# A change to a kernel

A Trainium2 kernel in raw Bass. Each change is traced through the code before it is run; then its result is given, and at the end why.

## The inputs

From the reference program:

~~~python
D_MODEL = 1024
BATCH = 1
SEQ = 512
DEPTH = 1
DEC_BATCH = 8
DEC_SEQ = 16
PAST_LEN = 256
CHUNK = 64
Q_BLOCK = 128
N_HEADS = 8
QK_HEAD_DIM = 64
V_HEAD_DIM = 2 * QK_HEAD_DIM
ATTN_WIDTH = N_HEADS * V_HEAD_DIM
D_RNN = 1024
N_RNN_BLOCKS = 8
RNN_BLOCK = D_RNN // N_RNN_BLOCKS
CONV_WIDTH = 4
RG_C = 8.0
N_GROUPS = 4
EXPERTS_PER_GROUP = 4
N_EXPERTS = N_GROUPS * EXPERTS_PER_GROUP
TOP_K_IN_GROUP = 2
D_EXPERT = 512
N_BRANCHES = 2
EPS = 1e-6
Q_COLS = N_HEADS * 2 * QK_HEAD_DIM
K_COLS = N_HEADS * 2 * QK_HEAD_DIM
V_COLS = ATTN_WIDTH
IN_WIDTH = Q_COLS + K_COLS + V_COLS + 2 * D_RNN + N_BRANCHES * D_MODEL
kernel_name = 'hybrid_diffattn_rglru_hmoe_stream_step'
~~~

The reference program's inputs, by name, type and shape:

~~~text
x_prompt: float32 [1, 512, 1024]
x_sample: float32 [8, 16, 1024]
cache_k: float32 [1, 8, 256, 8, 2, 64]
cache_v: float32 [1, 8, 256, 8, 128]
state_conv: float32 [1, 8, 3, 1024]
state_rnn: float32 [1, 8, 1024]
norm1_g: float32 [1, 1024]
w_in: float32 [1, 1024, 7168]
lambda_q1: float32 [1, 64]
lambda_k1: float32 [1, 64]
lambda_q2: float32 [1, 64]
lambda_k2: float32 [1, 64]
subln_g: float32 [1, 128]
w_attn_proj: float32 [1, 1024, 1024]
conv_w: float32 [1, 4, 1024]
conv_b: float32 [1, 1024]
w_rg_a: float32 [1, 8, 128, 128]
b_rg_a: float32 [1, 1024]
w_rg_i: float32 [1, 8, 128, 128]
b_rg_i: float32 [1, 1024]
rg_lambda: float32 [1, 1024]
w_rnn_proj: float32 [1, 1024, 1024]
b_gate: float32 [1, 2048]
w_out: float32 [1, 1024, 1024]
norm2_g: float32 [1, 1024]
w_group: float32 [1, 1024, 4]
b_group: float32 [1, 4]
w_router: float32 [1, 1024, 16]
b_router: float32 [1, 16]
w1: float32 [1, 16, 1024, 512]
w3: float32 [1, 16, 1024, 512]
w2: float32 [1, 16, 512, 1024]
final_norm_g: float32 [1024]
~~~

## The kernel

This version passes the check below. Parts that the changes do not touch are left out, as marked.

~~~python
from contextlib import ExitStack
import numpy as np
import concourse.bass as bass
from concourse import mybir
F32 = mybir.dt.float32
I32 = mybir.dt.int32
F32R = mybir.dt.float32r
ACT = mybir.ActivationFunctionType
ALU = mybir.AluOpType
AX = mybir.AxisListType
P = 128
D = 1024
KT = D // P
# ... lines 14 to 22 left out
FE = 512
# ... lines 24 to 63 left out
class Chain:
    def __init__(self, eng, sem, start=0):
        self.eng, self.sem, self.base, self.n = eng, sem, start, 0
    def at(self, base):
        self.base, self.n = base, 0
    def __call__(self, ins):
        self.n += 1
        ins.then_inc(self.sem, 1)
        self.eng.wait_ge(self.sem, self.base + self.n)
def build(nc, A, O):
    top = ExitStack()
    with top:
        def sb(name, shape, dt=F32, ctx=top):
            return ctx.enter_context(nc.sbuf_tensor(name, shape, dt))
        def sem(name):
            return top.enter_context(nc.semaphore(name))
# ... lines 80 to 89 left out
        xn2_d = nc.dram_tensor("xn2_scratch", (TOK, D), F32, kind="Internal").ap()
        y_d = nc.dram_tensor("block_outputs", ((NBLK + 1) * P, D), F32, kind="Internal").ap()
        xp = A["x_prompt"].rearrange("b (t p) d -> p (b t) d", p=P)
        xs = A["x_sample"].rearrange("b s d -> (b s) d")
        on = sb("on", [P, H, NQ, DV])
        mid = ExitStack()
        xh = sb("xh", [P, KT, TOK], F32R, ctx=mid)
        xl = sb("xl", [P, KT, TOK], F32R, ctx=mid)
        early = ExitStack()
        def sbe(name, shape, dt=F32):
            return early.enter_context(nc.sbuf_tensor(name, shape, dt, side="right"))
        raw = [sbe(f"raw{i}", [P, KT, P]) for i in range(2)]
        wh = sbe("wh", [P, KT, 5, P], F32R)
        wl = sbe("wl", [P, KT, 5, P], F32R)
        zcol = sbe("zcol", [P, 1])
        raw_in = [sem(f"raw_in{i}") for i in range(2)]
        highs, split, zcol_set = sem("highs"), sem("split"), sem("zcol_set")
        Q, K, V, XR, GR = range(5)
        ORDER = ((K, 0), (V, 0), (Q, 0), (XR, 0), (GR, 0), (K, 1), (V, 1), (Q, 1))
        EARLY = 3
        w_cols = A["w_in"][0].rearrange("(k p) n -> p k n", p=P)
        def need(eng, s, n):
            if not (isinstance(n, int) and n <= 0):
                eng.wait_ge(s, n)
        def load_tile(eng, n_static, n, j, h):
            refill(eng, raw_in[n_static % 2], split, n - 1)
            eng.dma_start(raw[n_static % 2][:, :, :], w_cols[:, :, j * D:][:, :, bass.ds(h * P, P)]) \
                .then_inc(raw_in[n_static % 2], 16)
        def refill(eng, arrived, s, n):
            if not isinstance(n, int):
                n = nc.snap(n)
                eng.wait_ge(arrived, 16)
            need(eng, s, n)
        def split_tile(pool, n_static, n, c, j):
            r = raw[n_static % 2]
            pool.wait_ge(raw_in[n_static % 2], c * 16)
            nc.gpsimd.tensor_tensor(wh[:, :, j, :], r[:, :, :], zcol[:, 0:1].rearrange("p (a b) -> p a b", a=1)
                                    .to_broadcast([P, KT, P]), ALU.add).then_inc(highs, 1)
            pool.wait_ge(highs, n + 1)
            nc.gpsimd.tensor_tensor(wl[:, :, j, :], r[:, :, :], wh[:, :, j, :].bitcast(F32), ALU.subtract) \
                .then_inc(split, 1)
        st1 = ExitStack()
        xt = sb("xt", [P, TT, D], ctx=st1)
        xn = sb("xn", [P, TT, D], ctx=st1)
        xnT = sb("xnT", [P, KT, TOK], ctx=st1)
        prow = sb("prow", [NROW, D], ctx=st1)
        srow = sb("srow", [32, D], ctx=st1)
        lvec = sb("lvec", [P, 4, DH], ctx=st1)
        ljunk = sb("ljunk", [P, 2, DH], ctx=st1)
        lsum = sb("lsum", [P, 4], ctx=st1)
        sq1 = sb("sq1", [P, D], ctx=st1)
        ss1 = sb("ss1", [P, 2, TT], ctx=st1)
        sp = sb("sp", [P, 6, KT], ctx=st1)
        cst_in, rows_in, lam_in = sem("cst_in"), sem("rows_in"), sem("lam_in")
        x_in = [sem(f"x_in{t}") for t in range(TT)]
        eps_set, squares, roots1 = sem("eps_set"), sem("squares"), sem("roots1")
# ... lines 146 to 152 stand in the diff
            @block.sync
            def _(sp_):
                sp_.dma_start(cst[:, :], A["shape_constants"]).then_inc(cst_in, 16)
                for r, n, src in ((R_CW, 4, A["conv_w"][0]), (R_CB, 1, A["conv_b"]), (R_BA, 1, A["b_rg_a"]),
                                  (R_BI, 1, A["b_rg_i"]), (R_LAM, 1, A["rg_lambda"]),
                                  (R_GA, 2, A["b_gate"].rearrange("l (g d) -> (l g) d", g=2)),
                                  (R_N1, 1, A["norm1_g"])):
                    sp_.dma_start(prow[r:r + n, :], src).then_inc(rows_in, 16)
                sp_.dma_start(srow[0:24, :], A["state_conv"].rearrange("l b w d -> (l b w) d")).then_inc(rows_in, 16)
                sp_.dma_start(srow[24:32, :], A["state_rnn"][0]).then_inc(rows_in, 16)
                for i, n in enumerate(("lambda_q1", "lambda_k1", "lambda_q2", "lambda_k2")):
                    sp_.dma_start(lvec[:, i, :], A[n].to_broadcast([P, DH])).then_inc(lam_in, 16)
                sp_.dma_start(subln[:, :], A["subln_g"].rearrange("l d -> d l")).then_inc(lam_in, 16)
                for t in range(TT):
                    src = xp[:, t, :] if t < NQ else xs
                    sp_.dma_start(xt[:, t, :], src).then_inc(x_in[t], 16)
                for n, (j, h) in enumerate(ORDER[:EARLY + 1]):
                    load_tile(sp_, n, n, j, h)
            @block.gpsimd
            def _(pool):
                nc.gpsimd.memset(zcol[:, :], 0.0).then_inc(zcol_set, 1)
                pool.wait_ge(zcol_set, 1)
                for n, (j, _) in enumerate(ORDER[:EARLY]):
                    split_tile(pool, n, n, n // 2 + 1, j)
            @block.scalar
            def _(act):
                act.wait_ge(lam_dots, 2)
                nc.scalar.activation(lsum[:, 2:4], lsum[:, 0:2], ACT.Exp).then_inc(lam_exps, 1)
                act.wait_ge(sp_in, 1)
                nc.scalar.activation(sp[:, 1, :], sp[:, 0, :], ACT.Exp).then_inc(sp_exp, 1)
                for t in range(TT):
                    act.wait_ge(x_in[t], 16)
                    nc.scalar.activation(sq1[:, :], xt[:, t, :], ACT.Square, accum_out=ss1[:, 0, t:t + 1]) \
                        .then_inc(squares, 1)
                    act.wait_ge(squares, t + 1)
                act.wait_ge(eps_set, 1)
                nc.scalar.activation(ss1[:, 1, :], ss1[:, 0, :], ACT.Sqrt, scale=1.0 / D,
                                     bias=eps_t[:, 0:1]).then_inc(roots1, 1)
                for u in range(2 * TT):
                    act.wait_ge(xnT_out, u + 1)
                    nc.scalar.activation(part(xh, u), part(xnT, u), ACT.Copy).then_inc(xh_ready, 1)
            @block.vector
            def _(dve):
                chain = Chain(dve, dve1)
                nc.vector.memset(eps_t[:, :], EPS).then_inc(eps_set, 1)
                dve.wait_ge(cols_turned, 1)
                nc.vector.tensor_copy(pcol[:, :, 0:NROW],
                                      bank[0][:, 0:KT * 16].rearrange("p (k r) -> p k r", r=16)[:, :, 0:NROW]) \
                    .then_inc(cols_out, 1)
                nc.vector.tensor_copy(scol[:, :, :], bank[1][:, 0:KT * 32].rearrange("p (k r) -> p k r", r=32)) \
                    .then_inc(cols_out, 1)
                dve.wait_ge(cols_out, 2)
                dve.wait_ge(lam_in, 16 * 5)
# ... lines 206 to 239 left out
                for u in range(2 * TT):
                    half = u % 2
                    dve.wait_ge(xn_turned, u + 1)
                    nc.vector.tensor_tensor(
                        part(xnT, u), bank[2 + u % 4][:, :].rearrange("p (k q) -> p k q", q=P),
                        pcol[:, 4 * half:4 * half + 4, R_N1:R_N1 + 1].to_broadcast([P, 4, P]),
# ... lines 246 to 267 left out
                                                       xn[:, t, (4 * half + k) * P:(4 * half + k + 1) * P], ident)
                        last.then_inc(xn_turned, 1)
        st1.close()
        yT = sb("yT", [P, KT, TOK], ctx=mid)
        oTs = sb("oTs", [P, H, P], ctx=mid)
        stc = sb("stc", [P, KT, 36], ctx=mid)
        tail = ExitStack()
        oraw = sb("oraw", [P, NQ, DV], ctx=tail)
        oms = sb("oms", [P, 4 * NQ], ctx=tail)
        thr = sb("thr", [P, TOK], ctx=tail)
        thi = sb("thi", [P, TOK], ctx=tail)
        gr = [sb(f"gr{i}", [P, TOK], ctx=tail) for i in range(2)]
        gw = sb("gw", [P, TOK], ctx=tail)
        ra = sb("ra", [P, TOK], ctx=tail)
        rw = sb("rw", [P, TOK], ctx=tail)
        h0t = sb("h0t", [P, NS], ctx=tail)
        hcol = [sb(f"hcol{i}", [P, NCOL + 32], ctx=tail) for i in range(2)]
        st2 = ExitStack()
        wrg = [sb(f"wrg{i}", [P, 2, P], ctx=st2) for i in range(2)]
        kc = sb("kc", [P, NS * 2, P], ctx=st2)
        vc = sb("vc", [P, NS * 2, P], ctx=st2)
        kvt = sb("kvt", [P, 3, TT, P], ctx=st2)
        qT = sb("qT", [P, TOK], ctx=st2)
        kT = sb("kT", [P, TOK], ctx=st2)
        qbd = sb("qbd", [P, NS, 2, DS], ctx=st2)
        ebuf = [sb(f"ebuf{i}", [P, 2, 512], ctx=st2) for i in range(2)]
        wT = [sb(f"wT{i}", [P, 512], ctx=st2) for i in range(2)]
        wTs = sb("wTs", [P, 3, P], ctx=st2)
        selc = sb("selc", [P, 2, 64], ctx=st2)
        stat = sb("stat", [P, 5, 10], ctx=st2)
        osq = ebuf[0][:, 1, :].rearrange("p (t c) -> p t c", c=DV)
        xpad = sb("xpad", [P, 3 + SEQ], ctx=st2)
        spad = sb("spad", [P, NS, 3 + DS], ctx=st2)
        xc = sb("xc", [P, TOK], ctx=st2)
        rh = thr
        kc_in, vc_in = sem("kc_in"), sem("vc_in")
        col_in = [sem(f"col_in{i}") for i in range(2)]
        kv_stored = sem("kv_stored")
        pr_done, pr_act, pr_dve = sem("pr_done"), sem("pr_act"), sem("pr_dve")
        pt_done, pt_out = sem("pt_done"), sem("pt_out")
        ss_done, sc_done, max_ready, exp_done = sem("ss_done"), sem("sc_done"), sem("max_ready"), sem("exp_done")
        selc_ready, comb_ready = sem("selc_ready"), sem("comb_ready")
        os_done, os_out, op_done, op_out = sem("os_done"), sem("os_out"), sem("op_done"), sem("op_out")
        conv_done, gcube, gtanh = sem("conv_done"), sem("gcube"), sem("gtanh")
        decay, ms_ready, roots2, rnn_done = sem("decay"), sem("ms_ready"), sem("roots2"), sem("rnn_done")
        init2, dve2 = sem("init2"), sem("dve2")
        BODY_STEPS, TAIL_STEPS = 22, 10
        STEPS2 = H * (BODY_STEPS + TAIL_STEPS)
        UNITS = ["xr0", "xr1", "kv0", "kv1", "kv2", "gr0", "gr1", "kv3", "kv4", "ra0", "ra1", "ri0", "ri1",
                 "q0", "q1", "kT0", "kT1", "kT2"]
        AHEAD = [u for u in UNITS if u[0] in "kq"]
        LAST = [u for u in UNITS if u[0] not in "kq"]
# ... lines 320 to 326 stand in the diff
            return [u for u in units if u[:2] in ("kv", "xr")]
        class Step:
            def __init__(self, i, h0, ahead=False):
                self.i, self.h0, self.par, self.h = i, h0, h0 % 2, i * 2 + h0
                self.first, self.last = isinstance(self.h, int) and self.h == 0, isinstance(self.h, int) and self.h == H - 1
                self.units = AHEAD if ahead else LAST if self.last else UNITS
                h = self.h
                self.u0 = 0 if ahead else h * len(UNITS) + len(AHEAD)
                self.a0 = 0 if ahead else h * len(by_act(UNITS)) + len(by_act(AHEAD))
                self.d0 = 0 if ahead else h * len(by_dve(UNITS)) + len(by_dve(AHEAD))
                self.before = [] if ahead else AHEAD if self.first else UNITS
                self.shift = 0 if ahead else len(AHEAD)
            def bank(self, name):
                return bank[(self.shift + self.units.index(name)) % RING]
            def done(self, eng, name):
                eng.wait_ge(pr_done, self.u0 + (self.units.index(name) + 1))
            def out(self, eng, name):
                for on_, s, n0 in ((by_act, pr_act, self.a0), (by_dve, pr_dve, self.d0)):
                    if name in on_(self.units):
                        eng.wait_ge(s, n0 + (on_(self.units).index(name) + 1))
            def free(self, eng, name):
                n = self.units.index(name) - RING
                if n >= 0:
                    self.out(eng, self.units[n])
                elif self.before:
                    old = self.before[n]
                    for on_, s, n0 in ((by_act, pr_act, self.a0), (by_dve, pr_dve, self.d0)):
                        if old in on_(self.before):
                            eng.wait_ge(s, n0 - (len(on_(self.before)) - on_(self.before).index(old) - 1))
        AHEAD_STEP, FIRST, FINAL = Step(0, 0, ahead=True), Step(0, 0), Step(0, H - 1)
        STEP_ORDER = ((XR, 1, "xr1"), (GR, 1, "gr1"), (K, 2, "kv4"), (V, 2, "kv4"), (Q, 2, "q1"))
        def tail_a(dve, chain, h):
            dve.wait_ge(decay, h + 1)
            chain(nc.vector.tensor_scalar(thr[:, :], ra[:, :], 1.0, None, ALU.add))
            chain(nc.vector.reciprocal(thr[:, :], thr[:, :]))
            dve.wait_ge(roots2, h * 2 + 1)
            nc.vector.tensor_scalar(ra[:, :], thr[:, :], 2.0, -1.0, ALU.mult, ALU.add)
            chain(nc.vector.tensor_tensor(rw[:, :], rw[:, :], thr[:, :], ALU.mult))
            chain(nc.vector.tensor_tensor(rw[:, :], rw[:, :], thi[:, :], ALU.mult))
        def tail_b(chain, h, par):
            a0 = ra[:, SEQ:TOK].rearrange("p (b q) -> p b q", q=DS)[:, :, 0]
            b0 = rw[:, SEQ:TOK].rearrange("p (b q) -> p b q", q=DS)[:, :, 0]
            chain(nc.vector.tensor_tensor(h0t[:, :], a0, hcol[par][:, NCOL + 24:NCOL + 32], ALU.mult))
            nc.vector.tensor_tensor(b0, b0, h0t[:, :], ALU.add)
            chain(nc.vector.memset(a0, 0.0))
            chain(nc.vector.tensor_tensor_scan(rh[:, :], ra[:, :], rw[:, :], 0.0, ALU.mult, ALU.add))
            nc.vector.tensor_scalar(stc[:, bass.ds(h, 1), 27:28], rh[:, SEQ - 1:SEQ]
                                    .rearrange("p (o c) -> p o c", o=1), 1.0, None, ALU.mult)
            nc.vector.tensor_scalar(
                stc[:, bass.ds(h, 1), 28:36],
                rh[:, SEQ:TOK].rearrange("p (o b q) -> p o b q", o=1, q=DS)[:, :, :, DS - 1],
                1.0, None, ALU.mult)
# ... lines 379 to 384 left out
        def norm_attention(dve, chain, h):
            dve.wait_ge(roots2, h * 2 + 2)
            chain(nc.vector.reciprocal(oms[:, 2 * NQ:3 * NQ], oms[:, NQ:2 * NQ]))
            nc.vector.tensor_tensor(
                on[:, bass.ds(h, 1), :, :].rearrange("p o t c -> p (o t) c"), oraw[:, :, :],
                oms[:, 2 * NQ:3 * NQ].rearrange("p (t o) -> p t o", o=1).to_broadcast([P, NQ, DV]),
                ALU.mult).then_inc(rnn_done, 1)
        with nc.Block() as block:
            @block.sync
            def _(sp_):
                def load_columns(h, par):
# ... lines 396 to 399 left out
                    for j, n in enumerate(("w_rg_a", "w_rg_i")):
                        sp_.dma_start(wrg[par][:, j, :], A[n][0, bass.ds(h, 1)].rearrange("o i j -> i (o j)")) \
# ... lines 402 to 414 left out
                k_src = A["cache_k"][0].rearrange("b s h m d -> b s (h m d)")
                v_src = A["cache_v"][0].rearrange("b s h d -> b s (h d)")
# ... lines 417 to 719 left out
            def _(dve):
# ... lines 721 to 764 left out
                def body(S):
# ... lines 766 to 826 left out
                    nc.vector.tensor_tensor(oraw[:, :, :], bank[7][:, :].rearrange("p (t c) -> p t c", c=DV),
                                            stat[:, 1:5, 6:7].to_broadcast([P, NQ, DV]), ALU.mult).then_inc(op_out, 1)
# ... lines 829 to 843 left out
        build_rest(nc, A, O, locals())
        mid.close()
def build_rest(nc, A, O, v):
    top, mid, bank, cst, ident, ones = (v[n] for n in ("top", "mid", "bank", "cst", "ident", "ones"))
    sb, sem, eps_t, pcol, subln = (v[n] for n in ("sb", "sem", "eps_t", "pcol", "subln"))
    tail, tail_a, tail_b, tail_c, norm_attention, rnn_done, dve2, steps2 = (
        v[n] for n in ("tail", "tail_a", "tail_b", "tail_c", "norm_attention", "rnn_done", "dve2", "STEPS2"))
    xh, xl, yT, on, oTs, stc = (v[n] for n in ("xh", "xl", "yT", "on", "oTs", "stc"))
# ... lines 852 to 865 left out
    srow2 = sb("srow2", [36, D], ctx=st3)
    zcol3 = sb("zcol3", [P, 1], ctx=st3)
    zero = sb("zero", [P, D], ctx=st3)
# ... lines 869 to 878 left out
    w_out = A["w_out"][0].rearrange("(k p) n -> p k n", p=P)
    w_cols = A["w_in"][0].rearrange("(k p) n -> p k n", p=P)
    gate0 = 5 * D
    GATE, BRANCH = range(2)
    roots3 = (tg, m2)
    with nc.Block() as block:
        @block.sync
        def _(sp_):
            def load_w(br, n, j):
# ... lines 888 to 891 left out
                src = w_cols[:, :, gate0 + br * D:gate0 + (br + 1) * D] if j == GATE else \
                    A[("w_attn_proj", "w_rnn_proj")[br]][0].rearrange("(k p) n -> p k n", p=P)
# ... lines 894 to 905 left out
            sp_.dma_start(on[:, :, :, :].rearrange("p k t c -> p k (t c)"), w_out[:, :, 0:D // 2]).then_inc(wo_in, 16)
# ... lines 907 to 917 left out
        def _(pool):
# ... lines 919 to 922 left out
            def split_w(s, j):
# ... lines 924 to 926 left out
                nc.gpsimd.tensor_tensor(w3h[j][:, :, :], wraw[j][:, :, :],
                                        zcol3[:, 0:1].rearrange("p (a b) -> p a b", a=1).to_broadcast([P, KT, P]),
# ... lines 929 to 1063 left out
            for k in range(KT):
                dve.wait_ge(y_high, k + 1)
                nc.vector.tensor_tensor(bl[:, k, :], yT[:, k, :], bh[:, k, :].bitcast(F32), ALU.subtract) \
                    .then_inc(y_low, 1)
            for g in range(2):
                dve.wait_ge(stc_turned, g + 1)
                nc.vector.tensor_copy(srow2[:, g * 512:(g + 1) * 512], bank[4 + g][0:36, :]).then_inc(st_out, 1)
            dve.wait_ge(mg_dve, 2 * KT + CREDIT)
            with dve.Fori(0, KT) as n:
                step(1, n)
    st3.close()
    tail.close()
    mid.close()
    x2 = sb("x2", [P, TT, D])
    w13 = [sb(f"w13_{i}", [P, 2, KT, FE]) for i in range(2)]
    w2b = [sb(f"w2_{i}", [P, FE // P, D]) for i in range(2)]
    wgt = sb("wgt", [P, 2, TT])
    slot = sb("slot", [P, 2, TT], I32)
    ovc = sb("ovc", [1, NE], I32)
    ovp = sb("ovp", [1, NE + 1], I32)
    idxt = sb("idxt", [P, NROWS])
    w13_in = [[sem(f"w13_in{half}{i}") for i in range(2)] for half in range(2)]
    w2_in = [sem(f"w2_in{i}") for i in range(2)]
    OUT_UNITS = [(0, 0), (1, 0), (0, 1), (1, 1)] + [(t, half) for t in range(2, TT) for half in range(2)]
    w1s = A["w1"][0].rearrange("e (k p) f -> e p k f", p=P)
    w3s = A["w3"][0].rearrange("e (k p) f -> e p k f", p=P)
    w2s = A["w2"][0].rearrange("e (k p) n -> e p k n", p=P)
    def load13(eng, e, par, half):
        k = slice(half * KT // 2, (half + 1) * KT // 2)
        for j, src in enumerate((w1s, w3s)):
            eng.dma_start(w13[par][:, j, k, :], src[bass.ds(e, 1), :, k, :].rearrange("o p k f -> p (o k) f")) \
                .then_inc(w13_in[half][par], 16)
    def load2(eng, e, par, s):
        eng.dma_start(w2b[par][:, :, :], w2s[bass.ds(e, 1)].rearrange("o p k n -> p (o k) n")).then_inc(s, 16)
    wo = (on[:, :, :, :].rearrange("p k t c -> p k (t c)"),
          sbr("wo1", [P, KT, D // 2], late)[:, :, :])
    st4 = ExitStack()
    g2 = sb("g2", [P, D], ctx=st4)
    xn2 = [sb(f"xn2_{i}", [P, D], ctx=st4) for i in range(2)]
    xn2T = sb("xn2T", [P, KT, P], ctx=st4)
    sq4 = sb("sq4", [P, 512], ctx=st4)
    wr = sb("wr", [P, KT, NG + NE], ctx=st4)
    rb = sb("rb", [P, NG + NE], ctx=st4)
    lg = sb("lg", [P, TT, NG + NE], ctx=st4)
    ss4 = sb("ss4", [P, 4, TT], ctx=st4)
    sm = sb("sm", [P, TT, 64], ctx=st4)
    oh = sb("oh", [P, 3, TT, NE], ctx=st4)
    rk = sb("rk", [P, 2, TT, NE], ctx=st4)
    ex = sb("ex", [P, 8, NE], ctx=st4)
    ex2 = sb("ex2", [P, TT, NE], ctx=st4)
    ohp = sb("ohp", [P, TT + 1, NE], ctx=st4)
    pr = sb("pr", [P, 6, 2, TT], ctx=st4)
# ... lines 1116 to 1124 stand in the diff
        @block.sync
        def _(sp_):
            for t in range(TT):
                if t == 2:
                    sp_.dma_start(wo[1], w_out[:, :, D // 2:]).then_inc(wo_in, 16)
                sp_.dma_start(x2[:, t, :], xp[:, t, :] if t < NQ else xs).then_inc(x2_in[t], 16)
            sp_.dma_start(g2[:, :], A["norm2_g"].to_broadcast([P, D])).then_inc(r_in, 16)
            sp_.dma_start(wr[:, :, 0:NG], A["w_group"][0].rearrange("(k p) n -> p k n", p=P)).then_inc(r_in, 16)
            sp_.dma_start(wr[:, :, NG:], A["w_router"][0].rearrange("(k p) n -> p k n", p=P)).then_inc(r_in, 16)
            sp_.dma_start(rb[:, 0:NG], A["b_group"].to_broadcast([P, NG])).then_inc(r_in, 16)
            sp_.dma_start(rb[:, NG:], A["b_router"].to_broadcast([P, NE])).then_inc(r_in, 16)
            for e in range(2):
                load13(sp_, e, e, 0)
                load13(sp_, e, e, 1)
                load2(sp_, e, e, w2_in[e])
            for t in range(TT):
                sp_.wait_ge(xn2_ready, t + 1)
                sp_.dma_start(xn2_d[t * P:(t + 1) * P, :], xn2[t % 2][:, :]).then_inc(xn2_stored[t % 2], 16)
            sp_.wait_ge(xn2_stored[0], 48)
            sp_.wait_ge(xn2_stored[1], 32)
        @block.tensor
        def _(pe):
            def route(t):
                pe.wait_ge(r_in, 80)
                pe.wait_ge(xn2_ready, t + 1)
                if t >= 1:
                    pe.wait_ge(x2t_out, 2 * t)
                for half in range(2):
                    for k in range(4):
                        c = (4 * half + k) * P
                        mm = nc.tensor.transpose(bank[4 + half][:, k * P:(k + 1) * P], xn2[t % 2][:, c:c + P], ident)
                    mm.then_inc(x2t_done, 1)
                pe.wait_ge(x2t_out, 2 * t + 2)
                for k in range(KT):
                    mm = nc.tensor.matmul(bank[6][:, t * 32:t * 32 + NG + NE], xn2T[:, k, :], wr[:, k, :],
                                          start=(k == 0), stop=(k == KT - 1))
                mm.then_inc(rt_done, 1)
            for u, (t, half) in enumerate(OUT_UNITS):
                if u < 4 and half != OUT_UNITS[u - 1][1]:
                    pe.wait_ge(wo_in, 16 * (half + 1))
                if u >= 4:
                    pe.wait_ge(x2_ready, u - 3)
                for k in range(KT):
                    mm = nc.tensor.matmul(bank[u % 4][:, :], mT[:, k, t * P:(t + 1) * P], wo[half][:, k, :],
                                          start=(k == 0), stop=(k == KT - 1))
                mm.then_inc(mo_done, 1)
                if half == 0:
                    continue
                if t >= 1:
                    route(t - 1)
            route(TT - 1)
            pe.wait_ge(oh_ready, TT)
# ... lines 1177 to 1188 left out
        def _(act):
            for t in range(TT):
# ... lines 1191 to 1193 left out
                for half in range(2):
                    ins = nc.scalar.activation(sq4[:, :], x2[:, t, half * 512:(half + 1) * 512], ACT.Square,
                                               accum_out=ss4[:, half, t:t + 1])
                    ins.then_inc(act4, 1) if half else ins.then_inc(ss_ready, 1)
                    if half == 0:
                        act.wait_ge(ss_ready, 2 * t + 1)
                act.wait_ge(act4, t + 1)
                nc.scalar.activation(ss4[:, 2, t:t + 1], ss4[:, 0, t:t + 1], ACT.Identity,
                                     bias=ss4[:, 1, t:t + 1]).then_inc(ss_ready, 1)
                act.wait_ge(ss_ready, 2 * t + 2)
                nc.scalar.activation(ss4[:, 3, t:t + 1], ss4[:, 2, t:t + 1], ACT.Sqrt, scale=1.0 / D,
                                     bias=eps_t[:, 0:1]).then_inc(root4, 1)
                act.wait_ge(x2t_done, 2 * t + 1)
                if t >= 1:
                    act.wait_ge(rt_done, t)
                nc.scalar.activation(xn2T[:, 0:4, :].rearrange("p k q -> p (k q)"), bank[4][:, :], ACT.Copy) \
                    .then_inc(x2t_out, 1)
                act.wait_ge(x2t_done, 2 * t + 2)
                nc.scalar.activation(xn2T[:, 4:8, :].rearrange("p k q -> p (k q)"), bank[5][:, :], ACT.Copy) \
                    .then_inc(x2t_out, 1)
# ... lines 1214 to 1216 left out
        def _(dve):
            chain = Chain(dve, dve4)
            for u, (t, half) in enumerate(OUT_UNITS):
# ... lines 1220 to 1227 left out
                dve.wait_ge(root4, t + 1)
# ... lines 1229 to 1231 left out
                nc.vector.scalar_tensor_tensor(xn2[t % 2][:, :], x2[:, t, :], ss4[:, 2, t:t + 1], g2[:, :],
                                               ALU.mult, ALU.mult).then_inc(xn2_ready, 1)
            dve.wait_ge(rt_done, TT)
            chain(nc.vector.tensor_tensor(
                lg[:, :, :], bank[6][:, 0:TT * 32].rearrange("p (t c) -> p t c", c=32)[:, :, 0:NG + NE],
                rb[:, :].rearrange("p (o c) -> p o c", o=1).to_broadcast([P, TT, NG + NE]), ALU.add))
# ... lines 1238 to 1246 left out
            def first_max(src, top_, hot, best):
                chain(nc.vector.tensor_reduce(top_, src, AX.X, ALU.max))
                tt(hot, src, top_.to_broadcast([P, TT, 4]), ALU.is_equal)
                tt(hot, hot, cst[:, K_DOWN:K_DOWN + 4].rearrange("p (o c) -> p o c", o=1).to_broadcast([P, TT, 4]),
                   ALU.mult)
                chain(nc.vector.tensor_reduce(best, hot, AX.X, ALU.max))
                tt(hot, hot, best.to_broadcast([P, TT, 4]), ALU.is_equal)
# ... lines 1254 to 1256 left out
            tt(col(0, 4), lg[:, :, 0:NG], gmax.to_broadcast([P, TT, 4]), ALU.subtract)
            tt(ein, lg[:, :, NG:NG + EG], ghot[:, :, 0:1].to_broadcast([P, TT, EG]), ALU.mult)
            for g in range(1, NG):
                tt(col(48, 4), lg[:, :, NG + g * EG:NG + (g + 1) * EG],
                   ghot[:, :, g:g + 1].to_broadcast([P, TT, EG]), ALU.mult)
# ... lines 1262 to 1269 left out
            for k, f in enumerate((f1, f2)):
                for g in range(NG):
                    ins = nc.vector.tensor_tensor(oh[:, k, :, g * EG:(g + 1) * EG], f,
                                                  ghot[:, :, g:g + 1].to_broadcast([P, TT, EG]), ALU.mult)
# ... lines 1274 to 1309 left out
            of_pairs(rank, r.rearrange("p (o t) e -> p o t e", o=1).to_broadcast([P, 2, TT, NE]))
            of_pairs(row, tmp.rearrange("p (o i e) -> p o i e", o=1, i=1).to_broadcast([P, 2, TT, NE]))
# ... lines 1312 to 1323 left out
            nc.vector.tensor_copy(slot[:, :, :], slotf)
            nc.vector.tensor_copy(ovc[:, :], ov[0:1])
            nc.vector.tensor_copy(ovp[:, 0:NE], pre[0:1])
            nc.vector.tensor_copy(ovp[:, NE:], incl[0:1, NE - 1:NE])
            dve.wait_ge(inv_done, 1)
            nc.vector.tensor_copy(idxt[:, :], bank[5][:, 0:NROWS])
    st4.close()
    late.close()
    gf = sb("gf", [P, D])
    st5 = ExitStack()
    UPC, DNC = KT, FE // P
    NCH = UPC + DNC
    RING5 = 4
    assert UPC % RING5 == 0 and NCH % RING5 == 0
    PER_DVE, PER_POOL = NCH // RING5 * (RING5 - 1), NCH // RING5
    UP_DVE, UP_POOL = UPC // RING5 * (RING5 - 1), UPC // RING5
    idx = sb("idx", [P, 1], I32, ctx=st5)
    xg = sb("xg", [P, D], ctx=st5)
    xeh = sb("xeh", [P, KT, P], F32R, ctx=st5)
    xel = sb("xel", [P, KT, P], F32R, ctx=st5)
    th = sb("th", [P, FE], ctx=st5)
    gg = sb("gg", [P, FE], ctx=st5)
    hTh = sb("hTh", [P, FE], F32R, ctx=st5)
    hTl = sb("hTl", [P, FE], F32R, ctx=st5)
    yb = sb("yb", [P, D], ctx=st5)
    ch = sb("ch", [P, RING5, 2, 512], F32R, ctx=st5)
    cl = sb("cl", [P, RING5, 2, 512], F32R, ctx=st5)
    gate = sb("gate", [P, 3], ctx=st5)
    gf_in, idx_in, xg_in, y_stored = sem("gf_in"), sem("idx_in"), sem("xg_in"), sem("y_stored")
    xt_done, xt_high, xt_low = sem("xt_done"), sem("xt_high"), sem("xt_low")
    used, ch_high, ch_low_dve, ch_low_pool = sem("used"), sem("ch_high"), sem("ch_low_dve"), sem("ch_low_pool")
    th_ready, s_ready, gg_ready = sem("th_ready"), sem("s_ready"), sem("gg_ready")
    ht_done, ht_high, ht_low = sem("ht_done"), sem("ht_high"), sem("ht_low")
    y_act, y_dve, held, gate_set = sem("y_act"), sem("y_dve"), sem("held"), sem("gate_set")
    class Turn:
        def __init__(self, b, up, down):
            self.b, self.up, self.down = b, up, down
            if down is None:
                self.n, self.nd, self.np = 0, 0, 0
            elif up is None:
                self.n, self.nd, self.np = b * NCH - NCH, b * PER_DVE - PER_DVE, b * PER_POOL - PER_POOL
            else:
                self.n = b * NCH - DNC
                self.nd, self.np = b * PER_DVE - (PER_DVE - UP_DVE), b * PER_POOL - (PER_POOL - UP_POOL)
        def raw(self, c):
            if c < UPC:
                return w13[self.up[0]][:, :, c, :]
            return w2b[self.down[0]][:, c - UPC, :].rearrange("p (j n) -> p j n", j=2)
        def high(self, eng, c):
            eng.wait_ge(ch_high, self.n + (c + 1))
        def low(self, eng, c):
            if c % RING5 == RING5 - 1:
# ... lines 1376 to 1383 stand in the diff
        def expert(e, up, down):
            if down is None:
                step(Turn(0, up, None))
            else:
                step(Turn(count(ovp, e, OVMAX) + e, up, down))
            n = count(ovc, e, TT - 1)
            with eng.If(n > 0):
                with eng.Fori(count(ovp, e, OVMAX - 1), count(ovp, e + 1, OVMAX)) as j:
                    step(Turn(j + (e + 1), up, up))
        expert(0, (0, 1), None)
        with eng.Fori(0, NE // 2 - 1) as i:
            expert(i * 2 + 1, (1, i + 1), (0, i + 1))
            expert(i * 2 + 2, (0, i + 2), (1, i + 1))
        expert(NE - 1, (1, NE // 2), (0, NE // 2))
        last(Turn(count(ovp, NE, OVMAX) + NE, None, (1, NE // 2)))
# ... lines 1399 to 1406 stand in the diff
                    b = sp_.value_load(ovp[0:1, bass.ds(e - 1, 1)], min_val=0, max_val=OVMAX) + (i * 2 + par)
                    sp_.wait_ge(used, b * NCH + UPC // 2)
                    load13(sp_, e, par, 0)
                    sp_.wait_ge(used, b * NCH + UPC)
# ... lines 1411 to 1416 stand in the diff
                pool.sem_inc(s, CREDIT)
            nc.gpsimd.memset(gate[:, 0:1], 0.0).then_inc(gate_set, 1)
            pool.wait_ge(gate_set, 1)
            def gather(b):
                if not isinstance(b, int) or b > 0:
                    pool.wait_ge(xt_done, b)
                pool.wait_ge(idx_in, b + 1)
                if not isinstance(b, int):
                    hold(b - 3)
                pool.indirect_dma_start(xg[:, :], None, xn2_d, bass.IndirectOffsetOnAxis(ap=idx[:, 0:1], axis=0)) \
                    .then_inc(xg_in, 16)
            def hold(n):
                pool.wait_ge(held, n + CREDIT)
                nc.gpsimd.tensor_tensor(gate[:, 1:2], gate[:, 0:1], gate[:, 0:1], ALU.add).then_inc(held, 1)
            def low(S, c):
                S.high(pool, c)
                nc.gpsimd.tensor_tensor(cl[:, c % RING5, :, :], S.raw(c), ch[:, c % RING5, :, :].bitcast(F32),
                                        ALU.subtract).then_inc(ch_low_pool, 1)
            def step(S):
                for c in range(RING5 - 1, UPC if S.down is None else NCH, RING5):
                    low(S, c)
                gather(S.b + 2)
            def last(S):
                low(S, NCH - 1)
                pool.wait_ge(xg_in, S.b * 16 + 32)
                hold(S.b - 1)
            gather(0)
            gather(1)
            each_block(pool, step, last)
        @block.tensor
        def _(pe):
            def chunk(S, c):
                S.low(pe, c)
                first, end = c in (0, UPC), c in (UPC - 1, NCH - 1)
                k = c if c < UPC else c - UPC
                ah, al = (xeh[:, k, :], xel[:, k, :]) if c < UPC else \
                    (hTh[:, k * P:(k + 1) * P], hTl[:, k * P:(k + 1) * P])
                for j in range(2):
                    out = bank[(2 if c < UPC else 5) + j][:, :]
                    high, low = ch[:, c % RING5, j, :], cl[:, c % RING5, j, :]
                    nc.tensor.matmul(out, ah, high, start=first, stop=False)
                    nc.tensor.matmul(out, ah, low, start=False, stop=False)
                    mm = nc.tensor.matmul(out, al, high, start=False, stop=end)
                mm.then_inc(used, 1)
            def turn_tokens(b):
                pe.wait_ge(xg_in, b * 16 + 16)
                if not isinstance(b, int) or b > 0:
                    pe.wait_ge(xt_high, b)
                    pe.wait_ge(xt_low, b)
                for k in range(KT):
                    mm = nc.tensor.transpose(bank[k // 4][:, k % 4 * P:(k % 4 + 1) * P], xg[:, k * P:(k + 1) * P],
                                             ident)
                mm.then_inc(xt_done, 1)
            def turn_hidden():
                for k in range(DNC):
                    mm = nc.tensor.transpose(bank[4][:, k * P:(k + 1) * P], gg[:, k * P:(k + 1) * P], ident)
                mm.then_inc(ht_done, 1)
            def down(S):
# ... lines 1475 to 1478 left out
                for c in range(UPC, NCH):
# ... lines 1480 to 1501 left out
        def _(act):
            def high(S, c):
# ... lines 1504 to 1507 left out
                if S.down is not None or c >= RING5:
                    act.wait_ge(used, S.n + (c - RING5 + 1))
# ... lines 1510 to 1516 left out
            def outputs(S, final=False):
                n = S.b + 1 if final else S.b
                act.wait_ge(y_stored, n * 16 + (CREDIT - 16))
                act.wait_ge(used, S.b * NCH if final else n * NCH - DNC)
# ... lines 1521 to 1529 left out
            def step(S):
# ... lines 1531 to 1538 left out
                if S.down is not None:
                    hidden(S)
                    for c in range(UPC, NCH):
# ... lines 1542 to 1546 left out
            def last(S):
# ... lines 1548 to 1550 left out
                for c in range(UPC, NCH):
# ... lines 1552 to 1558 left out
        def _(dve):
# ... lines 1560 to 1575 left out
            def outputs(S, final=False):
                n = S.b + 1 if final else S.b
                dve.wait_ge(y_stored, n * 16 + (CREDIT - 16))
                dve.wait_ge(used, S.b * NCH if final else n * NCH - DNC)
                nc.vector.tensor_copy(yb[:, 512:D], bank[6][:, :]).then_inc(y_dve, 1)
            def hidden(S):
                dve.wait_ge(ht_high, S.b)
                nc.vector.tensor_tensor(hTl[:, :], bank[4][:, :], hTh[:, :].bitcast(F32), ALU.subtract) \
                    .then_inc(ht_low, 1)
            def step(S):
                for c in range(UPC):
                    if c % RING5 < RING5 - 1:
                        low(S, c)
                    elif c < RING5 and S.down is not None:
                        outputs(S)
                    elif c < RING5:
                        turned(0)
                if S.down is not None:
                    hidden(S)
                    for c in range(UPC, NCH):
                        if c % RING5 < RING5 - 1:
                            low(S, c)
                turned(S.b + 1)
                dve.wait_ge(th_ready, S.b + 1)
                nc.vector.scalar_tensor_tensor(gg[:, :], th[:, :], 1.0, bank[2][:, :], ALU.add, ALU.mult) \
                    .then_inc(s_ready, 1)
                dve.wait_ge(s_ready, S.b + 1)
                nc.vector.scalar_tensor_tensor(gg[:, :], gg[:, :], 0.5, bank[3][:, :], ALU.mult, ALU.mult) \
                    .then_inc(gg_ready, 1)
            def last(S):
                outputs(S)
                hidden(S)
                for c in range(UPC, NCH - 1):
                    low(S, c)
                outputs(S, True)
            indices(0)
            each_block(dve, step, last)
    st5.close()
    st6 = ExitStack()
    yg = [sb(f"yg{t}", [P, 2, D], ctx=st6) for t in range(TT)]
    sq6 = sb("sq6", [P, D], ctx=st6)
    yo = [sb(f"yo{i}", [P, D], ctx=st6) for i in range(2)]
    ss6 = sb("ss6", [P, 3, TT], ctx=st6)
    yg_in = [sem(f"yg_in{t}") for t in range(TT)]
    yo_stored = [sem(f"yo_stored{i}") for i in range(2)]
    x3_ready, sq6_ready, root6, yo_ready, dve6 = sem("x3_ready"), sem("sq6_ready"), sem("root6"), sem("yo_ready"), sem("dve6")
    yp = O["y_prompt"].rearrange("b (t p) d -> p (b t) d", p=P)
    ysm = O["y_sample"].rearrange("b s d -> (b s) d")
    with nc.Block() as block:
        @block.gpsimd
        def _(pool):
            for t in range(TT):
                for k in range(2):
                    pool.indirect_dma_start(yg[t][:, k, :], None, y_d,
                                            bass.IndirectOffsetOnAxis(ap=slot[:, k, t:t + 1], axis=0)) \
                        .then_inc(yg_in[t], 16)
        @block.vector
        def _(dve):
            chain = Chain(dve, dve6)
            def scale_out(t):
                dve.wait_ge(root6, t + 1)
                chain(nc.vector.reciprocal(ss6[:, 2, t:t + 1], ss6[:, 1, t:t + 1]))
                if t >= 2:
                    dve.wait_ge(yo_stored[t % 2], 16 * (t // 2))
                nc.vector.scalar_tensor_tensor(yo[t % 2][:, :], x2[:, t, :], ss6[:, 2, t:t + 1], gf[:, :],
                                               ALU.mult, ALU.mult).then_inc(yo_ready, 1)
            for t in range(TT):
                dve.wait_ge(yg_in[t], 32)
                chain(nc.vector.scalar_tensor_tensor(x2[:, t, :], yg[t][:, 0, :], wgt[:, 0, t:t + 1],
                                                     x2[:, t, :], ALU.mult, ALU.add))
                nc.vector.scalar_tensor_tensor(x2[:, t, :], yg[t][:, 1, :], wgt[:, 1, t:t + 1],
                                               x2[:, t, :], ALU.mult, ALU.add).then_inc(x3_ready, 1)
                if t >= 1:
                    scale_out(t - 1)
            scale_out(TT - 1)
        @block.scalar
        def _(act):
            for t in range(TT):
                act.wait_ge(x3_ready, t + 1)
                nc.scalar.activation(sq6[:, :], x2[:, t, :], ACT.Square, accum_out=ss6[:, 0, t:t + 1]) \
                    .then_inc(sq6_ready, 1)
                act.wait_ge(sq6_ready, t + 1)
                nc.scalar.activation(ss6[:, 1, t:t + 1], ss6[:, 0, t:t + 1], ACT.Sqrt, scale=1.0 / D,
                                     bias=eps_t[:, 0:1]).then_inc(root6, 1)
        @block.sync
        def _(sp_):
            sp_.wait_ge(gf_in, 16)
            for t in range(TT):
                sp_.wait_ge(yo_ready, t + 1)
                sp_.dma_start(yp[:, t, :] if t < NQ else ysm, yo[t % 2][:, :]).then_inc(yo_stored[t % 2], 16)
            sp_.wait_ge(yo_stored[0], 48)
            sp_.wait_ge(yo_stored[1], 32)
    st6.close()
_INS = ["x_prompt", "x_sample", "cache_k", "cache_v", "state_conv", "state_rnn", "norm1_g", "w_in",
        "lambda_q1", "lambda_k1", "lambda_q2", "lambda_k2", "subln_g", "w_attn_proj", "conv_w", "conv_b",
        "w_rg_a", "b_rg_a", "w_rg_i", "b_rg_i", "rg_lambda", "w_rnn_proj", "b_gate", "w_out", "norm2_g",
        "w_group", "b_group", "w_router", "b_router", "w1", "w3", "w2", "final_norm_g"]
_OUTS = [("y_prompt", (1, SEQ, D)), ("y_sample", (NS, DS, D)),
         ("new_k_prompt", (1, 1, SEQ, H, 2, DH)), ("new_v_prompt", (1, 1, SEQ, H, DV)),
         ("new_conv_prompt", (1, 1, CW - 1, D)), ("new_rnn_prompt", (1, 1, D)),
         ("new_k_sample", (1, NS, DS, H, 2, DH)), ("new_v_sample", (1, NS, DS, H, DV)),
         ("new_conv_sample", (1, NS, CW - 1, D)), ("new_rnn_sample", (1, NS, D))]
def kernel(**inputs):
    import concourse.bacc as bacc
    from concourse.bass_utils import run_bass_kernel_spmd
    nc = bacc.Bacc("TRN2", target_bir_lowering=False, num_devices=1)
    arrays = {name: np.ascontiguousarray(inputs[name]) for name in _INS}
    arrays["shape_constants"] = shape_constants()
    A = {n: nc.dram_tensor(f"in_{n}", a.shape, mybir.dt.from_np(a.dtype), kind="ExternalInput").ap()
         for n, a in arrays.items()}
    O = {n: nc.dram_tensor(f"out_{n}", s, F32, kind="ExternalOutput").ap() for n, s in _OUTS}
    build(nc, A, O)
    r = run_bass_kernel_spmd(nc, [{f"in_{n}": a for n, a in arrays.items()}], core_ids=[0])
    return tuple(r.results[0][f"out_{n}"] for n, _ in _OUTS)
~~~

## The check

Each version is built for the chip and then run in the instruction-level simulator with its race detector on. The run must end, and the outputs must be finite and agree with the reference within bounds. A version can fail by a data race, a semaphore race, a deadlock, NaN or inf, wrong values, a read of memory that it has not written, or a refusal by the build. The simulator fills memory that was never written with NaN and refuses most reads of bytes that still belong to an earlier tile.

## Change 1, to the kernel above

~~~diff
--- before.py
+++ after.py
@@ -146,7 +146,7 @@
         xn_ready, cols_turned, cols_out = sem("xn_ready"), sem("cols_turned"), sem("cols_out")
         xn_turned, xnT_out, xh_ready = sem("xn_turned"), sem("xnT_out"), sem("xh_ready")
         lam_dots, lam_exps, sp_in, sp_exp = sem("lam_dots"), sem("lam_exps"), sem("sp_in"), sem("sp_exp")
-        dve1, act1 = sem("dve1"), sem("act1")
+        dve1 = sem("dve1")
         def part(x, u):
             return x[:, 4 * (u % 2):4 * (u % 2) + 4, u // 2 * P:(u // 2 + 1) * P]
         with nc.Block() as block:
@@ -320,7 +320,6 @@
         RING = 3
         assert len(UNITS) % RING == 0
         NT = 9
-        TILES = 5
         def by_act(units):
             return [u for u in units if u[:2] not in ("kv", "xr")]
         def by_dve(units):
@@ -1116,9 +1115,9 @@
     at_place = sb("at_place", [P, 2 * TT, P], ctx=st4)
     at_block = sb("at_block", [P, 2 * TT, NROWS], ctx=st4)
     r_in, mo_done, x2_ready = sem("r_in"), sem("mo_done"), sem("x2_ready")
-    ss_ready, root4, rec4, xn2_ready = sem("ss_ready"), sem("root4"), sem("rec4"), sem("xn2_ready")
+    ss_ready, root4, xn2_ready = sem("ss_ready"), sem("root4"), sem("xn2_ready")
     xn2_stored = [sem(f"xn2_stored{i}") for i in range(2)]
-    x2t_done, x2t_out, rt_done, rt_out = sem("x2t_done"), sem("x2t_out"), sem("rt_done"), sem("rt_out")
+    x2t_done, x2t_out, rt_done = sem("x2t_done"), sem("x2t_out"), sem("rt_done")
     gl_ready, ge_ready, ranks_done, oh_ready = sem("gl_ready"), sem("ge_ready"), sem("ranks_done"), sem("oh_ready")
     hot_ready, inv_done, dve4, act4 = sem("hot_ready"), sem("inv_done"), sem("dve4"), sem("act4")
     with nc.Block() as block:
@@ -1376,8 +1375,6 @@
                 eng.wait_ge(ch_low_pool, self.np + (c // RING5 + 1))
             else:
                 eng.wait_ge(ch_low_dve, self.nd + (c // RING5 * (RING5 - 1) + c % RING5 + 1))
-        def outputs_made(self, eng):
-            eng.wait_ge(used, self.b * NCH - DNC)
     def each_block(eng, step, last):
         def count(row, e, top_):
             return eng.value_load(row[0:1, bass.ds(e, 1)], min_val=0, max_val=top_)
@@ -1399,8 +1396,6 @@
     with nc.Block() as block:
         @block.sync
         def _(sp_):
-            sp_.dma_start(gf[:, :], A["final_norm_g"].rearrange("(o d) -> o d", o=1).to_broadcast([P, D])) \
-                .then_inc(gf_in, 16)
             with sp_.Fori(0, NE // 2 - 1) as i:
                 for par in range(2):
                     e = i * 2 + (2 + par)
@@ -1411,6 +1406,8 @@
                     load13(sp_, e, par, 1)
                     sp_.wait_ge(used, b * NCH + (UPC + NCH))
                     load2(sp_, e, par, w2_in[par])
+            sp_.dma_start(gf[:, :], A["final_norm_g"].rearrange("(o d) -> o d", o=1).to_broadcast([P, D])) \
+                .then_inc(gf_in, 16)
         @block.gpsimd
         def _(pool):
             for s in (y_stored, held):
~~~

### Trace

1. The hunks, in order.
- Semaphore `act1` is no longer allocated; `dve1` stays.
- The Python constant `TILES = 5` goes.
- Semaphores `rec4` and `rt_out` go; `ss_ready, root4, xn2_ready, x2t_done, x2t_out, rt_done` stay.
- The method `Turn.outputs_made`, a wait on `used`, goes.
- On the sync queue of the expert block, the DMA of `final_norm_g` into `gf`, with `gf_in` +16, moves from before the `Fori` to after it.

2. `act1`: does any printed line use it? In the first block the scalar engine increments `lam_exps`, `sp_exp`, `squares`, `roots1`, `xh_ready`; vector builds `Chain(dve, dve1)`. No printed line names `act1`. Lines 206 to 239 and 246 to 267 are left out, but they belong to the vector, gpsimd or tensor code of that block, while the whole scalar body is printed. Nothing visible breaks.

3. `TILES`: the printed loops use `TT`, `NQ`, `KT`. `build_rest` takes names by `v[n]` from `locals()`; the printed tuples hold `steps2`, `tail_a` and others, not `TILES`. Lines 852 to 865 are left out and cannot be read. No printed use remains.

4. `rec4`, `rt_out`: the scalar code of the router block increments `act4`, `ss_ready`, `root4`, `x2t_out`. The tensor code waits on `x2t_out` and increments `x2t_done`, `rt_done`. Vector waits on `root4` and `rt_done`, and increments `xn2_ready`. Does the reuse of bank 6 need `rt_out`? Each t writes within its own 32 columns, from t*32, and vector reads after `rt_done >= TT`. No printed reader of either name exists.

5. Fewer semaphores shift the numbering of later ones. Could a later semaphore inherit a stale value? All come from `top.enter_context` and live to the end, so no number is shared; the count falls by three, below the 256 per core.

6. `outputs_made`: `wait_ge(used, self.b * NCH - DNC)`. Both printed `outputs` functions write their own `used` wait inline, so a call to the method is not needed there. Lines 1475 to 1501, 1504 to 1516, 1521 to 1529, 1531 to 1558 and 1560 to 1575 are partly hidden; the scalar `outputs` already shows its `used` wait before its hidden lines. Being a definition only, its removal emits no instruction change unless called.

7. The moved DMA. Is `gf` allocated and its place free? `gf = sb("gf", [P, D])` comes after `st4.close()` and `late.close()`, outside the block. The place may overlay router-block bytes, but that block ended before either position. `gf` is allocated on the top context, ahead of `idx`, `xg` and the rest in `st5`, so it shares no bytes with them.

8. Who reads `gf`? Only `scale_out(t)` in the last block, in `scalar_tensor_tensor(yo..., gf[:, :], ...)`. What orders it after the DMA? In the last block sync does `sp_.wait_ge(gf_in, 16)`, but vector has no `gf_in` wait in print: it waits on `yg_in[t]`, `root6`, `yo_stored`. The sync wait precedes only the output stores. The reading vector engine can reach `scale_out(0)` without sync having passed it.

9. Does the end of the expert block order it instead? A block's end joins the engines, but a DMA issued on sync is complete only at its semaphore: the Trainium skill's DMA page says the data has landed only once the full increment has arrived. So sync issuing it last gives no completion. Nothing in sync's code after the loop waits on `gf_in`.

10. Timing before: the DMA was issued at the block's start, and ran ahead of all loads, yet was equally without a vector wait. Was there another chain before? After it, sync issued `load13`, `load2` with `w13_in`, `w2_in`; waits by scalar or vector on these do not cover `gf_in`, as completion is not FIFO per issuing engine. The passing code therefore had the same missing edge in print, unless a hidden line holds the wait, such as 1560 to 1575 at the start of vector's body in that block (`indices`, `low`, `turned`).

11. Consider both cases. If vector waits on `gf_in` at its start, before `each_block`: would moving make a cycle? Sync's `Fori` waits `used >= b*NCH + 4`, and `used` needs vector's low chunks, so it would deadlock. If the wait stands nowhere but in the last sync block, the order rests on time. Sync's last iteration (i = 6, par = 1, e = 15) issues `load2` once `used >= b*NCH + 20`, b the turn of expert 13's base; then `gf`. Experts 14 and 15 still follow, each at least 12 chunks, plus the last downs and stores. The 512 KiB of `gf` lands within microseconds, well before the block ends.

12. Does the detector then see a race? It accepted the earlier form, whose `gf` write had no visible vector wait, and the DMA still finishes long before the block's end. Sync's loop waits and all engines' `Fori` structure are unchanged. The loads for experts 2 and 3 wait on `used` anyway.

13. Weighing: the removed names have no printed users. The riskiest access is vector's `gf` read in `scale_out`; no printed vector wait on `gf_in` closes it, only sync's `wait_ge(gf_in, 16)` in the same block and the long work between. A race is the main alternative; passing is forecast as likelier.

Verdict before the run: it passes the check (chance of passing: 77 in 100).

### Result

The version failed with a data race.

~~~text
RaceCondition: Single-core race (core 0)
READ(gf) without proper synchronization with prior op WRITE(gf) that updates gf_in to 16, but this READ only waited on gf_in >= 0. The prior op is SDMA packets on HWDGE queue of SP (qSPDynamicHW) engines 0,1,2,3,4,5,6,7,8,9,10,11,12,13,14,15 (#289 on engine 0).
Prior Instruction I-5296 :  SP DMACopy out=[dt.float32@gf_set:[[1024, 128], [1, 1024]]] in=[dt.float32@in_final_norm_g_set:[[0, 128], [1, 1024]]] queue=qSPDynamicHW mode=Copy oob_is_err=True cce_op=AluOpType.bypass single_packet=False ant_dge_precooked=True  update:S[gf_in]+=16
Current Instruction I-8768 : DVE TensorScalarPtr wait:S[dve6]>=3 out=[dt.float32@yo0_set:[[1024, 128], [1, 1024]]] in=[dt.float32@x2_set:[[5120, 128], [1, 1024]], dt.float32@ss6_set+10:[[15, 128], [1, 1]], dt.float32@gf_set:[[1024, 128], [1, 1024]]] op0=AluOpType.mult reverse0=False op1=AluOpType.mult reverse1=False apply_transpose=False is_tensor_scalar_addr=False is_scalar_tensor_tensor=True is_tensor_tensor_scan=False negate_second_output=False  update:S[yo_ready]++1
~~~

## Trying a fix

Step 8 found it: I-5296 is the moved `gf` load on SP, I-8768 the first product in `scale_out`. I-8768 carries only `dve6` >= 3, and its engine has `gf_in` >= 0. The vector engine needs its own `gf_in` >= 16 before `scale_out`.

~~~diff
--- before.py
+++ after.py
@@ -1637,4 +1637,5 @@
                 nc.vector.scalar_tensor_tensor(yo[t % 2][:, :], x2[:, t, :], ss6[:, 2, t:t + 1], gf[:, :],
                                                ALU.mult, ALU.mult).then_inc(yo_ready, 1)
+            dve.wait_ge(gf_in, 16)
             for t in range(TT):
                 dve.wait_ge(yg_in[t], 32)
~~~

The wait stands on the reading engine ahead of all five `scale_out` calls, so every read of `gf` follows the full count. The moved load is the only printed increment of `gf_in`, is issued in the preceding block and needs nothing from the last block, so no cycle arises. The sync wait still passes, since a wait takes nothing away. No space or semaphore is added; what remains is a hidden second fault, such as another access that the early load's place ordered. Chance of passing: 93 in 100.

The patched version passed the check.

The run confirms that the vector engine's wait closes the reported race and that no second fault shows; the patched version was not run on a chip. It cures the fault and keeps the moved load. It also holds the sums into `x2`, which do not read `gf`; inside `scale_out` it would hold less. "needs its own" is too strong: `sp_.wait_ge(gf_in, 16)` after the load, before that block's end, would also order the read.

## Why change 1 failed

The rule: a read must be ordered after the DMA's full semaphore count, or after that of a later DMA on its queue that covers it. The Trainium skill's DMA page adds that each engine's increment lands only after that engine's earlier writes. With all 16 engines used by both, a full count on a later `load13` or `load2` therefore covered `gf`, likely through waits in left-out lines. After the move, no load follows it in that block.

On a chip the ordering is equally missing. Real lateness is improbable, since expert 15's work follows, and no run shows harm: not run.

The trace in hindsight. Steps 8 and 9 found the unordered read; step 10 let it go. It said the load waits "do not cover `gf_in`, as completion is not FIFO per issuing engine". The page's counterexample is a later DMA on fewer engines; `gf` and the loads each lead with 128 partitions, so all 16 engines are used. Step 12's "It accepted the earlier form" treated the two positions as equal, and its "long before the block's end" offered duration as order. Step 13 let sync's wait and "the long work between" stand for the missing edge, and neither orders the vector engine's read.

Step 11 also miscounted. For e = 15, b is `ovp[14] + 13`, which is expert 13's last turn, and its base only where the inner `Fori` of that expert runs no turn, and `used >= b * 12 + 20` is met after expert 14's first turn. Only expert 15's 12 chunks and the final 4 downs are certain to follow, not 12 for each of experts 14 and 15.

To carry over. When a DMA is moved later on its queue and no wait on its semaphore, on any engine, is ordered before its reader, check which later DMA on that queue and the same engines used to cover it and whether any still follows it, with its full count waited for, before the read. Elapsed time never replaces that wait.
